# A change to a kernel

A Trainium2 kernel in Tile. Each change is traced through the code before it is run; then its result is given, and at the end why.

## The inputs

From the reference program:

~~~python
D_MODEL = 1024
BATCH = 1
SEQ = 1024
DEPTH = 1
HEAD_DIM = 64
GRID_W = 64
NA_HEADS = 8
NA_KH_MAX = 8
NA_KW = 16
NA_QCB = NA_KW
NA_SPAN = 2 * NA_KW
SW_HEADS = 8
SW_KV_HEADS = 2
SW_WINDOW = 128
SW_BLOCK = 128
T5_BUCKETS = 32
T5_MAX_DIST = 128
FFN_HIDDEN = -(-8 * D_MODEL // (3 * 256)) * 256
A_W = NA_HEADS * HEAD_DIM
B_QW = SW_HEADS * HEAD_DIM
B_KVW = SW_KV_HEADS * HEAD_DIM
IN_WIDTHS = [A_W, A_W, A_W, B_QW, B_KVW, B_KVW, D_MODEL, D_MODEL]
IN_WIDTH = sum(IN_WIDTHS)
IN_SPLITS = list(np.cumsum(IN_WIDTHS)[:-1])
RMS_EPS = 1e-6
NEG_INF = -1e30
kernel_name = "hybrid_natten_swa_gated_encoder_block"
_drawn_inputs = setup_inputs
def setup_inputs(seed: int = 0) -> dict:
    key = jax.random.key(seed)
    ks = jax.random.split(key, 18)
    f32 = jnp.float32
    def w(k, shape, fan_in):
        return jax.random.normal(k, shape, f32) * fan_in ** -0.5
    def gain(k, shape):
        return 1.0 + 0.05 * jax.random.normal(k, shape, f32)
    return {
        "x": jax.random.normal(ks[0], (BATCH, SEQ, D_MODEL), f32),
        "norm_mix": gain(ks[1], (DEPTH, D_MODEL)),
        "w_in": w(ks[2], (DEPTH, D_MODEL, IN_WIDTH), D_MODEL),
        "q_norm_a": gain(ks[3], (DEPTH, HEAD_DIM)),
        "k_norm_a": gain(ks[4], (DEPTH, HEAD_DIM)),
        "rpb_a": 0.1 * jax.random.normal(ks[5], (DEPTH, 2 * NA_KH_MAX - 1, 2 * NA_KW - 1, NA_HEADS), f32),
        "q_norm_b": gain(ks[6], (DEPTH, HEAD_DIM)),
        "k_norm_b": gain(ks[7], (DEPTH, HEAD_DIM)),
        "sink_b": 1.0 + 0.5 * jax.random.normal(ks[8], (DEPTH, SW_HEADS), f32),
        "t5_table": 0.1 * jax.random.normal(ks[9], (T5_BUCKETS, SW_HEADS), f32),
        "w_branch_a": w(ks[10], (DEPTH, A_W, D_MODEL), A_W),
        "w_branch_b": w(ks[11], (DEPTH, B_QW, D_MODEL), B_QW),
        "w_out": w(ks[12], (DEPTH, D_MODEL, D_MODEL), D_MODEL),
        "norm_ffn": gain(ks[13], (DEPTH, D_MODEL)),
        "w_gate": w(ks[14], (DEPTH, D_MODEL, FFN_HIDDEN), D_MODEL),
        "w_up": w(ks[15], (DEPTH, D_MODEL, FFN_HIDDEN), D_MODEL),
        "w_down": w(ks[16], (DEPTH, FFN_HIDDEN, D_MODEL), FFN_HIDDEN),
    }
def setup_inputs(seed=0):
    import zlib
    import numpy as np
    out = dict(_drawn_inputs(seed))
    spreads = {}
    factors = {'norm_mix': 5.489,
     'q_norm_a': 8.0,
     'k_norm_a': 8.0,
     'rpb_a': 6.878,
     'q_norm_b': 8.0,
     'k_norm_b': 8.0,
     'sink_b': 8.0,
     't5_table': 8.0,
     'norm_ffn': 6.508}
    for name, (base, spread) in spreads.items():
        noise = np.random.default_rng([zlib.crc32(name.encode()), seed]).standard_normal(out[name].shape)
        drawn = base * np.exp(spread * noise) if base else spread * noise
        out[name] = __import__('jax').numpy.asarray(drawn.astype(out[name].dtype))
    for name, factor in factors.items():
        out[name] = (out[name] * factor).astype(out[name].dtype)
    return out
~~~

## The kernel

This version passes the check below. Parts that the changes do not touch are left out, as marked.

~~~python
from contextlib import ExitStack
import numpy as np
import concourse.bass as bass
import concourse.tile as tile
from concourse import mybir
from concourse.masks import make_identity
from concourse._compat import with_exitstack
F32 = mybir.dt.float32
F32R = mybir.dt.float32r
AF = mybir.ActivationFunctionType
ALU = mybir.AluOpType
AX = mybir.AxisListType
T = 1024
D = 1024
FFN = 2816
HD = 64
NEG = -1e30
EPS = 1e-6
@with_exitstack
def block_kernel(ctx, tc, x, xt, small, w_in, rpb, t5, w_ba, w_bb, w_out, w_gate, w_up, w_down,
                 onehot, swmask, namask, out):
    nc = tc.nc
    P = 128
    cst = ctx.enter_context(tc.tile_pool(name="cst", bufs=1))
    big = ctx.enter_context(tc.tile_pool(name="big", bufs=1))
    wp = ctx.enter_context(tc.tile_pool(name="wp", bufs=1))
    hx = ctx.enter_context(tc.tile_pool(name="hx", bufs=1))
    psp = ctx.enter_context(tc.tile_pool(name="psp", bufs=1, space=bass.MemoryType.PSUM))
    drp = ctx.enter_context(tc.tile_pool(name="drp", bufs=1, space=bass.MemoryType.DRAM))
    ctx.enter_context(tc.manual_schedule(engines={mybir.EngineType.PE}))
    BANKS = {"pj": 3, "s": 2, "t": 2, "o": 1}
    RING = ("pj", "pj", "s", "s", "t", "t", "pj", "o")
    def bank(tag, name):
        return psp.tile([P, 512], F32, tag=tag, name=name, bufs=BANKS[tag])
    def f(ap):
        return ap.bitcast(F32)
    def split(hi, lo, src, eng=None, scale=None):
        if scale is None:
            a = nc.scalar.copy(hi, src)
            b = (eng or nc.vector).tensor_tensor(lo, src, f(hi), ALU.subtract)
        else:
            a = nc.scalar.activation(hi, src, AF.Copy, scale=scale)
            b = nc.vector.scalar_tensor_tensor(lo, src, scale, f(hi), op0=ALU.mult, op1=ALU.subtract)
        return a.ins, b.ins
    NWU = 8
    def w_hi(name):
        return wp.tile([P, 512], F32R, tag="whi", name=name + "h", bufs=NWU)
    def w_lo(name):
        return wp.tile([P, 512], F32R, tag="wlo", name=name + "l", bufs=NWU)
    def w_stage(name):
        return wp.tile([P, 1024], F32, tag="wst", name=name + "s", bufs=2)
    def slot_u(nm, dt=F32):
        return big.tile([P, T], dt, tag="U", name=nm, bufs=8)
    def slot_v(nm, dt=F32):
        return big.tile([P, T], dt, tag="V", name=nm, bufs=8)
    def operand(tag, nm):
        z = big.tile([P, 2, 512], F32R, tag=tag, name=nm, bufs=16 if tag == "H" else 8)
        return z[:, 0, :], z[:, 1, :]
    sum_rows = {}
    def load_pair(j, room, put):
        sum_rows[j] = [room(f"x{z}{j}") for z in "eo"]
        for a, z in enumerate(sum_rows[j]):
            put(z, xt[tok(2 * j + a), :])
    def dma(dst, src):
        tc.keep_in_program_order(nc.sync.dma_start(dst, src))
    def temp2(nm):
        return hx.tile([P, 1024], F32, tag="T", name=nm, bufs=2)
    def half_cols(h):
        return slice(h * 512, h * 512 + 512)
    def tok(t):
        return slice(t * P, (t + 1) * P)
    ident = cst.tile([P, P], F32, name="ident")
    make_identity(nc, ident)
    mhalf = cst.tile([P, 16], F32, name="mhalf")
    nc.gpsimd.memset(mhalf, -0.5)
    cols = cst.tile([P, 28], F32, name="cols")
# ... lines 77 to 81 left out
    ones = cst.tile([P, P], F32, name="ones")
# ... lines 83 to 89 left out
    rows_rs = cst.tile([P, 8], F32, name="rows_rs")
    rows_eps = cst.tile([P, 8], F32, name="rows_eps")
    wide_rs = [cst.tile([P, 512], F32, name=f"wide_rs{c}") for c in range(2)]
    def load_x(c, j, kk=None):
        r = slice(256 * j, 256 * j + 256) if kk is None else tok(2 * j + kk)
        dst = xts[c][j] if kk is None else xts[c][j][:, kk:kk + 1, :]
        nc.sync.dma_start(dst, xt[r, half_cols(c)].rearrange("(k p) t -> p k t", p=P))
    def feature(k, c):
        split(*h[k][c], xts[c][k // 2][:, k % 2, :], scale=gmix[:, k:k + 1])
    rows = {}
    def load_rows(t):
        rows[t] = slot_u(f"rows{t}")
        nc.sync.dma_start(rows[t], x[tok(t), :])
    def row_norm(c):
        d = slice(4 * c, 4 * c + 4)
        for t in range(4 * c, 4 * c + 4):
            nc.scalar.activation(rows[t], rows[t], AF.Square, accum_out=rows_rs[:, t:t + 1])
        nc.gpsimd.tensor_scalar(rows_rs[:, d], rows_rs[:, d], 1.0 / D, EPS, op0=ALU.mult, op1=ALU.add)
        nc.gpsimd.tensor_scalar(rows_eps[:, d], rows_rs[:, d], HD * EPS, 1.0, op0=ALU.mult, op1=ALU.mult)
        nc.gpsimd.tensor_tensor(rows_rs[:, d], rows_rs[:, d], mhalf[:, 0:4], ALU.pow)
    def wide_norm(c, ps):
        dg = wp.tile([P, 512], F32, tag="whi", name=f"diag{c}", bufs=NWU)
        for j in range(4):
            nc.vector.tensor_scalar_mul(dg[:, tok(j)], ident, rows_rs[:, 4 * c + j:4 * c + j + 1])
        for j in range(4):
            nc.tensor.matmul(ps[:, tok(j)], ones, dg[:, tok(j)], start=True, stop=True)
        nc.scalar.copy(wide_rs[c], ps)
    def load_small():
        nc.scalar.dma_start(cols, small)
        nc.vector.tensor_scalar_mul(nsink, nsink, -1.0)
        for b in "ab":
            nc.vector.tensor_scalar_mul(gk[b], gk[b], HD ** 0.5)
    warm = cst.tile([P, 1], F32, name="warm")
# ... lines 123 to 125 left out
    o_dram = drp.tile([8 * P, T], F32, name="o_dram")
    swe = drp.tile([8, 512], F32, name="swe")
    nae = drp.tile([64, 744], F32, name="nae")
    g_dram = drp.tile([32 * P, 512], F32, name="g_dram")
    y_dram = drp.tile([9 * P, 512], F32, name="y_dram")
    x1_dram = drp.tile([D, T], F32, name="x1_dram")
    f_dram = drp.tile([18 * P, 512], F32, name="f_dram")
    u_dram = drp.tile([77 * P, 512], F32, name="u_dram")
    vnat = drp.tile([2 * T, HD], F32, name="vnat")
    order = [("na", 0), ("sw", 0), ("na", 1), ("sw", 1), ("na", 2), ("na", 3)]
    def group_columns(kind, idx):
        if kind == "na":
            return ((128 * idx, 128), (512 + 128 * idx, 128), (1024 + 128 * idx, 128)), 2, 2
        return ((1536 + 256 * idx, 256), (2048 + 64 * idx, 64), (2176 + 64 * idx, 64)), 4, 1
    class GroupWeights:
        def __init__(self, gi, spare=()):
            self.gi, self.spare = gi, spare
            self.ranges = group_columns(*order[gi])[0]
            self.st, self.his, self.los = [], [], []
        def load(self, u):
            st = (self.spare[u - 2] if self.spare and u > 1 else w_stage(f"wg{self.gi}_{u}"))[:, :768]
            st = st.rearrange("p (k c) -> p k c", k=2)
            c0 = 0
            for off, w in self.ranges:
                nc.sync.dma_start(st[:, :, c0:c0 + w],
                                  w_in[0, u * 256:(u + 1) * 256, off:off + w].rearrange("(k p) c -> p k c", p=P))
                c0 += w
            self.st.append(st)
        def split(self, k):
            hi, lo = w_hi(f"wg{self.gi}_{k}"), w_lo(f"wg{self.gi}_{k}")
            split(hi[:, :384], lo[:, :384], self.st[k // 2][:, k % 2, :], nc.gpsimd if k % 2 and self.gi > 1 else nc.vector)
            self.his.append(hi)
            self.los.append(lo)
        def all(self):
            for u in range(4):
                self.load(u)
                self.split(2 * u)
                self.split(2 * u + 1)
            return self
# ... lines 165 to 167 left out
    def pop(pending):
        if pending:
            pending.pop(0)()
            if len(pending) == 1:
                pending.pop(0)()
    def projection(gi, weights, pending, after=None):
# ... lines 174 to 186 left out
        SIDES = [(slice(e * HD, e * HD + HD), slice(HD - e * HD, 2 * HD - e * HD)) for e in range(2)]
        def both(parts):
            if gi:
                for part in parts:
                    part()()
            else:
                for low in [part() for part in parts]:
                    low()
        def layout(s0):
            sw = kind == "sw"
            def rev_put(z, own, oth, src, g):
                if sw:
                    def to(z, rows):
                        return z[rows, :].rearrange("p (b r h x) -> p b r h x", b=8, r=2, h=2)[:, :, :, 1 - s0 // 4, :]
                    src = src.rearrange("p (b r x) -> p b r x", b=8, r=2)[:, :, ::-1, ::-1]
                else:
                    def to(z, rows):
                        return z[rows, s0 * P:(s0 + 4) * P].rearrange("p (b x) -> p b x", b=4)
                    src = src.rearrange("p (b x) -> p b x", b=4)[:, :, ::-1]
                hi_of, lo_of = to(z, own), to(z, oth)
                nc.scalar.activation(hi_of, src, AF.Copy, scale=g)
                return lambda: nc.vector.scalar_tensor_tensor(lo_of, src, g, f(hi_of), op0=ALU.mult, op1=ALU.subtract)
            def spot(tp, rows, j):
                return tp[rows, :].rearrange("p (r s c) -> p s r c", s=4, r=16)[:, j] if sw else tp[rows, tok(j)]
            def rows16(z):
                return z.rearrange("p (r x) -> p r x", r=16) if sw else z
            def put(z, rows):
                if not sw:
                    return z[rows, s0 * P:(s0 + 4) * P]
                return z[rows, :].rearrange("p (r h x) -> p r h x", r=16, h=2)[:, :, s0 // 4, :]
            def put_both(z, own, oth, src, g):
                nc.scalar.activation(put(z, own), rows16(src), AF.Copy, scale=g)
                return lambda: nc.vector.scalar_tensor_tensor(put(z, oth), rows16(src), g, f(put(z, own)),
                                                              op0=ALU.mult, op1=ALU.subtract)
            def pair(p_):
                tq = bank("pj" if gi or not s0 else "t", f"tq{gi}_{s0}_{p_}")
                for j in range(4):
                    nc.tensor.transpose(spot(tq, slice(0, P), j), qns[s0 + j][:, tok(p_)], ident)
                both([lambda e=e, own=own, oth=oth: rev_put(q[2 * p_ + e], own, oth, tq[own, :], gq[b][own, :])
                      for e, (own, oth) in enumerate(SIDES)])
            def keys():
                tk = bank("pj" if gi else "o", f"tk{gi}_{s0}")
                for j in range(4):
                    nc.tensor.transpose(spot(tk, slice(0, nk * HD), j), qns[s0 + j][:, nq * HD:nqk], ident)
                both([lambda e=e, own=own, oth=oth: put_both(k1[e], own, oth, tk[own, :], gk[b][own, :])
                      for e, (own, oth) in enumerate(SIDES[:nk])])
                for e, (own, oth) in enumerate(SIDES[:nk]):
                    for c in ([slice(0, T)] if s0 and kind == "sw" else
                              [slice(s0 * P, s0 * P + 512)] if kind == "na" else []):
                        nc.sync.dma_start(f(k2[e][oth, c]), f(k1[e][own, c]))
                        nc.sync.dma_start(f(k2[e][own, c]), f(k1[e][oth, c]))
            def done():
                if s0 == 4:
                    if late_v:
                        split(v[0][:, :, 0, :], v[0][:, :, 1, :], late_v.pop())
                    ready.add(gi)
            return [keys] + [lambda p_=p_: pair(p_) for p_ in range(nq // 2)] + [done]
        def multiply(ps, t, k):
            lh, ll = (z[:, tok(t % 4)] for z in h[k][t // 4])
            nc.tensor.matmul(ps[:, :384], lh, his[k][:, :384], start=(k == 0), stop=False)
            nc.tensor.matmul(ps[:, :384], lh, los[k][:, :384], start=False, stop=False)
            nc.tensor.matmul(ps[:, :384], ll, his[k][:, :384], start=False, stop=(k == 7))
        def finish(tiles):
            n, t0 = len(tiles), tiles[0][0]
            ss = ap.tile([P, 16], F32, tag="ss", name=f"ss{gi}_{t0}", bufs=4)[:, :n * nh]
            norms = ss.rearrange("p (t h) -> p t h", h=nh)
            for i, (t, ps) in enumerate(tiles):
                qn = ap.tile([P, 320], F32, tag="qn", name=f"qn{gi}_{t}", bufs=7)
# ... lines 255 to 264 left out
            for t, ps in tiles:
# ... lines 266 to 269 left out
                else:
                    vs = ap.tile([P, HD], F32, tag="vs", name=f"vs{gi}_{t}", bufs=2)
# ... lines 272 to 327 left out
    def load_units(nm, src, n):
        st = w_stage(nm).rearrange("p (k c) -> p k c", c=P)
        nc.sync.dma_start(st[:, :n, :], src.rearrange("(k p) c -> p k c", p=P))
        blocks = []
        for u in range(n // 4):
            hi, lo = w_hi(f"{nm}_{u}"), w_lo(f"{nm}_{u}")
            split(hi, lo, st[:, 4 * u:4 * u + 4, :].rearrange("p k c -> p (k c)"))
            blocks += [(hi[:, tok(kk)], lo[:, tok(kk)]) for kk in range(4)]
        return blocks
    def product(ps, blocks, moving):
        n = len(blocks)
        for k, ((wh, wl), (mh, ml)) in enumerate(zip(blocks, moving)):
            nc.tensor.matmul(ps, wh, mh, start=(k == 0), stop=False)
            nc.tensor.matmul(ps, wh, ml, start=False, stop=False)
            nc.tensor.matmul(ps, wl, mh, start=False, stop=(k == n - 1))
            yield 0.648
    def run(gen):
        for _ in gen:
            pass
    def gate_weights(br, d):
        off = (2304, 3328)[br] + d * P
        return load_units(f"wg{br}{d}", w_in[0, :, off:off + P], 8)
    def gate_rows(d, br, half):
        row = (4 * d + 2 * br + half) * P
        return g_dram[row:row + P, :]
    def plain_gate(d, br, wg, step=None, room=()):
        for half in range(2):
            pg = bank("pj", f"pg{d}_{br}_{half}")
            for k, cost in enumerate(product(pg, wg, [h[k][half] for k in range(8)])):
                if step:
                    step(half, k)
                yield cost
            raw = room[half] if room else wp.tile([P, 512], F32, tag=("whi", "wlo")[half],
                                                  name=f"graw{d}_{br}_{half}", bufs=NWU)
            nc.vector.tensor_mul(raw, pg, wide_rs[half])
            nc.sync.dma_start(gate_rows(d, br, half), raw)
# ... lines 364 to 371 left out
            def step(half, k):
                if i == 0 and not half and k in (1, 4):
                    wide_norm(k // 4, bank("pj", f"wide{k}"))
                if i == 1 and not half and k in (0, 4):
                    load_pair(k // 4, slot_v, dma)
                if (half, k) == (0, 7):
                    step.next = gate_weights(*todo[i + 1][::-1])
                if (half, k) in ((0, 6), (1, 3), (2, 1)):
                    pop(pending)
# ... lines 381 to 390 left out
    with tc.tile_pool(name="at", bufs=1) as ap:
        att["pool"] = ap
        def window_table():
            oh = ap.tile([P, 512], F32, tag="bias", name="oh", bufs=2)
            swm = ap.tile([P, 512], F32, tag="bias", name="swm", bufs=2)
            t5s = ap.tile([P, 8], F32, name="t5s")
            nc.scalar.dma_start(oh[:32, :], onehot)
            nc.scalar.dma_start(swm[:8, :], swmask)
            nc.scalar.dma_start(t5s[:32, :], t5)
            yield
            pe = bank("t", "pswe")
            nc.tensor.matmul(pe[:8, :], t5s[:32, :8], oh[:32, :], start=True, stop=True)
            nc.vector.tensor_add(swm[:8, :], pe[:8, :], swm[:8, :])
            nc.sync.dma_start(swe, swm[:8, :])
        def load_tables():
            for h in range(8):
                src = rpb[h:h + 1, :, :]
                nc.sync.dma_start(nae[8 * h:8 * h + 8, :].rearrange("p (a b) -> p a b", b=24),
                                  bass.AP(src.tensor, src.offset, [[1, 8], [31, 31], [1, 24]]))
        def load_bias(hd):
            kind, h = hd["kind"], hd["h"]
            bt = hd["table"] = ap.tile([P, 768], F32, tag="bias", name=f"b{kind}{h}", bufs=2)
            if kind == "sw":
                src = swe[h:h + 1, 0:384]
                nc.sync.dma_start(bt[:, :384], bass.AP(src.tensor, src.offset, [[1, P], [1, 384]]))
                return
            hd["raw"] = ap.tile([P, 384], F32, tag="braw", name=f"br{kind}{h}", bufs=1)
            src = nae[8 * h:8 * h + 1, 0:384]
            nc.sync.dma_start(hd["raw"], bass.AP(src.tensor, src.offset, [[24, 16], [744, 8], [1, 384]]))
            nc.sync.dma_start(bt, namask)
        def bias_table(hd):
            bt = hd["table"]
            if hd["kind"] == "sw":
                return lambda qb: bt[:, 128:384] if qb == 0 else (bt[:, 0:256] if qb == 7 else bt[:, 0:384])
            v = hd["raw"].rearrange("p (a d b) -> p d a b", a=16, d=3)
            for o in (0, 384):
                ins = nc.vector.tensor_add(
                    bt[:, o:o + 384].rearrange("p (d a b) -> p d a b", d=3, a=16), v,
                    bt[:, o:o + 384].rearrange("p (d a b) -> p d a b", d=3, a=16))
                if hd is not heads[0]:
                    tc.keep_in_program_order(ins)
            return lambda qb: bt[:, 512:768] if qb == 0 else (bt[:, 384:640] if qb == 7 else bt[:, 0:384])
        heads = []
        for gi, (kind, idx) in enumerate(order):
# ... lines 435 to 438 left out
        def scores(hd, qb):
# ... lines 440 to 448 left out
            E = ap.tile([P, 388], F32, tag="E", name="E" + nm_, bufs=5)
            nm = ap.tile([P, 2], F32, tag="nm", name="nm" + nm_, bufs=5)
# ... lines 451 to 462 left out
        def flip(hd, kb):
# ... lines 464 to 470 left out
            ph = ap.tile([P, 384], F32R, tag="ph", name="ph" + nm_, bufs=4)
            pl = ap.tile([P, 384], F32R, tag="pl", name="pl" + nm_, bufs=4)
# ... lines 473 to 475 left out
        def store_half(hd, half):
            gi, e = hd["gi"], hd["hl"] % 2
            pair = (gi, hd["hl"] // 2)
            if pair not in of_tiles:
                of_tiles[pair] = ap.tile([P, T], F32, tag="of", name=f"of{gi}_{hd['hl']}", bufs=1)
            of = of_tiles[pair]
            own, oth = slice(e * HD, e * HD + HD), slice(HD - e * HD, 2 * HD - e * HD)
            O = hd["O"][half]
            if hd["kind"] == "na":
                dst, sh = of[own, half_cols(half)], lambda z: z
            else:
                dst = of[own, :].rearrange("p (s r c) -> p r s c", r=16, s=8)[:, 8 * half:8 * half + 8]
                sh = lambda z: z.rearrange("p (r s c) -> p r s c", r=8, s=8)
            nc.scalar.copy(dst, sh(O[oth, :]))
            nc.vector.tensor_add(dst, sh(O[own, :]), dst)
# ... lines 491 to 513 left out
        def fill(target):
            done_chunks[0] = max(done_chunks[0], target)
            while done_chunks[1] < done_chunks[0]:
                if next(fill_it, None) is None:
                    done_chunks[1] = 1 << 30
                done_chunks[1] += 1
# ... lines 520 to 522 left out
        LT, LP = 3, 5
# ... lines 524 to 588 left out
    ORDER = (1, 5, 6, 2, 7, 3, 4)
    FIRST = (1, 2, 5, 6, 7, 3, 4)
    EARLY = (1, 2, 3, 5, 6, 7, 4)
    LAST2 = (1, 5, 6, 7, 3, 2, 4)
    hp = ctx.enter_context(tc.tile_pool(name="hp", bufs=1, reuse_waits="tile"))
    LO, HI = half_cols(0), half_cols(1)
    def scratch(nm):
        return hp.tile([P, 512], F32, tag="S", name=nm, bufs=2)
    def weight_sum(nm):
        return hp.tile([P, 512], F32, tag="ws", name=nm, bufs=6)
    def scratch2(nm):
        return hp.tile([P, 1024], F32, tag="e4", name=nm, bufs=4)
    def w_stage2(nm):
        return hp.tile([P, 1024], F32, tag="wf", name=nm, bufs=2)
    def halves(z):
        return z[:, LO], z[:, HI]
    def two(z, n=4):
        z = z[:, :2 * n * P].rearrange("p (j a c) -> p a j c", a=2, c=P)
        return [z[:, 0], z[:, 1]]
    def in_turn(*gens):
        gens = list(gens)
        while gens:
            gens = [g for g in gens if next(g, gens) is not gens]
    def bank_sets():
        return [{b: bank(t, f"bank{b}{i}") for b, t in zip("XYVZ", tags)}
                for i, tags in enumerate((("s", "pj", "s", "pj"), ("t", "pj", "t", "o")))]
    chain = []
    def in_chain(hi, lo, src, sums=lambda: None):
        with ExitStack() as line:
            for ins in chain:
                line.enter_context(tc.issue_after(ins))
            sums()
            chain[:] = split(hi, lo, src)
    class Seven:
        turn = 0
        def __init__(self, nm, a, n, mv, sets, early=False):
            self.nm, self.n, self.mv, self.early = nm, n, mv, early
            self.banks = sets[Seven.turn % 2]
            Seven.turn += 1
            (a11, a12), (a21, a22) = a
            s = [None] + [weight_sum(f"s{i}{nm}")[:, :n * P].rearrange("p (j c) -> p j c", c=P) for i in range(1, 5)]
            self.sums = {1: (s[1], a21, a22, ALU.add), 2: (s[2], a11, s[1], ALU.subtract),
                         3: (s[3], a21, a11, ALU.subtract), 4: (s[4], a12, s[2], ALU.add)}
            self.src = {1: a11, 2: a12, 3: s[4], 4: a22, 5: s[1], 6: s[2], 7: s[3]}
            self.parts = {}
        def add_up(self, *which):
            for i in which:
                if i in self.sums:
                    nc.vector.tensor_tensor(*self.sums.pop(i))
        def prepare(self, p):
            if p not in self.parts:
                hi, lo = self.parts[p] = w_hi(f"{self.nm}_{p}"), w_lo(f"{self.nm}_{p}")
                in_chain(*(z[:, :self.n * P].rearrange("p (j c) -> p j c", c=P) for z in (hi, lo)), self.src[p],
                         lambda: self.add_up(*{5: (1,), 6: (1, 2), 7: (3,), 3: (1, 2, 4)}.get(p, ())))
            return self.parts[p]
        def step(self, p):
            hi, lo = self.prepare(p)
            z = {1: "X", 2: "X", 5: "V", 6: "Z" if self.early else "Y", 3: "Y"}.get(p, "Z")
            ps = self.banks[z]
            for j in range(self.n):
                bh, bl = self.mv[p][j]
                first, end = j == 0 and (p in (1, 5) or self.early and p == 3), j == self.n - 1
                nc.tensor.matmul(ps, hi[:, tok(j)], bh, start=first, stop=False, skip_group_check=True)
                nc.tensor.matmul(ps, hi[:, tok(j)], bl, start=False, stop=False, skip_group_check=True)
                nc.tensor.matmul(ps, lo[:, tok(j)], bh, start=False, stop=end, skip_group_check=True)
            if p == 1 or p == 6 and not self.early:
                nc.scalar.copy(self.banks["Z" if self.early or p == 6 else "Y"], ps)
# ... lines 656 to 672 left out
        def rest(self, b21):
            self.update({2: (b21, self.gb), 4: (self.t4, None)})
            if self.gb is None:
                nc.vector.tensor_tensor(self.t4, b21, self.t2, ALU.add)
            else:
                nc.vector.scalar_tensor_tensor(self.t4, b21, self.gb, self.t2, op0=ALU.mult, op1=ALU.add)
            return self
# ... lines 680 to 683 left out
    def gate_loads(d):
        st = [w_stage(f"ga{d}"), w_stage2(f"gb{d}")]
        for br in range(2):
            off = (2304, 3328)[br] + d * P
            (nc.sync.dma_start if d < 4 else dma)(st[br].rearrange("p (k c) -> p k c", c=P),
                w_in[0, :, off:off + P].rearrange("(k p) c -> p k c", p=P))
        return Seven(f"g{d}", [two(z) for z in st], 4, mv, sets, early=d < 4)
    def gate_pair(d, order, then={}):
# ... lines 692 to 694 left out
        def out(br, half, dst, src):
            nc.vector.tensor_mul(dst, src, wide_rs[half])
            dma(gate_rows(d, br, half), dst)
        for p in order:
            s.prepare(p) if d > 3 else None
        for p in order:
# ... lines 701 to 715 left out
            elif p == 4:
                out(1, 0, gb[:, LO], z)
            then.get(p, lambda: None)()
            yield
    sets = bank_sets()
# ... lines 721 to 748 left out
    def load_o(r0, half):
        for r in range(r0, r0 + 4):
            o_rows[r, half] = hi, lo = operand("H", f"o{r}_{half}")
            dma(f(lo), o_dram[tok(r), half_cols(half)])
            split(hi, lo, f(lo))
    wb, sgs = {}, {}
    def load_branch(d):
        st = w_stage(f"wb{d}")
        for br in (1, 0):
            dma(st[:, half_cols(br)].rearrange("p (k c) -> p k c", c=P),
                (w_ba, w_bb)[br][0, :, tok(d)].rearrange("(k p) c -> p k c", p=P))
        for br in (1, 0):
            hi, lo = w_hi(f"wb{br}{d}"), w_lo(f"wb{br}{d}")
            in_chain(hi, lo, st[:, half_cols(br)])
            wb[d, br] = [(hi[:, tok(k)], lo[:, tok(k)]) for k in range(4)]
    def load_sg(d, half):
        for br in (1, 0):
            z = sgs[d, half, br] = weight_sum(f"sg{d}_{half}_{br}")
            dma(z, gate_rows(d, br, half))
    def prefetch(d):
        if d < 8:
            pairs[d] = gate_loads(d)
        else:
            load_branch(d - 8)
    def gates(d, order, then={}):
        return gate_pair(d, order, {order[3]: lambda: prefetch(d + 2)} | then)
    in_turn(gates(2, EARLY), gates(3, EARLY))
    for d in range(4, 6):
        run(gates(d, ORDER))
    run(gates(6, ORDER, {4: lambda: load_o(4, 0)}))
    def behind_two():
        load_branch(1)
        load_o(4, 1)
    def behind_three():
        load_sg(0, 0)
        load_o(0, 1)
    run(gate_pair(7, ORDER, {5: lambda: load_o(0, 0), 2: behind_two, 3: behind_three}))
    sets = bank_sets()
    my = {}
    for p, tag in ((1, "U"), (5, "U"), (6, "V"), (2, "V")):
        my[p] = [None] * 4
    def out_loads(i):
        st = [w_stage(f"wo{i}_0"), w_stage2(f"wo{i}_1")]
        for a in range(2):
            dma(st[a].rearrange("p (k c) -> p k c", c=P),
                w_out[0, :, tok(2 * i + a)].rearrange("(k p) c -> p k c", p=P))
        return Seven(f"o{i}", [two(z) for z in st], 4, my, sets)
    turns = [(2 * j + e, half) for j in range(4) for half in range(2) for e in range(2)]
    y = {}
    for n, (d, half) in enumerate(turns):
        j, c = d // 2, half_cols(half)
        if half == 0:
            y[d] = scratch2(f"y{d}")
        if n + 1 < len(turns):
            load_sg(*turns[n + 1])
        for br in (1, 0):
            sg = sgs[d, half, br]
            nc.scalar.activation(sg, sg, AF.Sigmoid)
        for br in (1, 0):
            pb = bank(RING[(2 * n + 1 - br) % 8], f"pb{d}_{br}_{half}")
            sg = sgs[d, half, br]
            run(product(pb, wb[d, br], [o_rows[4 * br + r, half] for r in range(4)]))
            if br:
                nc.vector.tensor_mul(y[d][:, c], pb, sg)
            else:
                nc.vector.tensor_mul(sg, pb, sg)
                nc.vector.tensor_add(y[d][:, c], y[d][:, c], sg)
        if half == 0:
            p = 2 if d % 2 else 1
            my[p][j] = operand("U" if p == 1 else "V", f"y{p}_{j}")
            split(*my[p][j], y[d][:, c])
            if j < 3:
                load_branch(d + 2)
            elif d == 7:
                my[7], my[3] = ([operand("H", f"y{p}_{i}") for i in range(4)] for p in (7, 3))
                for m, q in enumerate((7, 3)):
                    for i in range(3):
                        hi, lo = my[q][i]
                        row = (3 * m + i) * P
                        dma(f(lo), y_dram[row:row + P, :])
                        split(hi, lo, f(lo))
        elif d % 2:
            (b11, b12), (b21, b22) = halves(y[d - 1]), halves(y[d])
            t = TokenSums(f"y{j}", b11, b12, b22).rest(b21)
            for p in (5, 6):
                my[p][j] = operand("U" if p == 5 else "V", f"y{p}_{j}")
                split(*my[p][j], t[p][0])
            for m, p in enumerate((7, 3, 4)):
                row = (3 * m + j) * P
                if j < 3:
                    dma(y_dram[row:row + P, :], t[p][0])
        if n == len(turns) - 2:
            pairs = {i: out_loads(i) for i in range(2)}
    my[4] = [operand("H", f"y4_{j}") for j in range(4)]
    for q in (7, 3, 4):
        for i in range(4) if q == 4 else (3,):
            hi, lo = my[q][i]
            if i < 3:
                row = (6 + i) * P
                dma(f(lo), y_dram[row:row + P, :])
            split(hi, lo, f(lo) if i < 3 else t[q][0])
    NF = FFN // P
    hid = {}
    def prefetch_ffn(i):
        if i >= NF:
            return prefetch_down(i - NF)
        st = [w_stage(f"wg{i}_"), w_stage2(f"wu{i}_")]
        for t, w in zip(st, (w_gate, w_up)):
            dma(t.rearrange("p (k c) -> p k c", c=P), w[0, :, tok(i)].rearrange("(k p) c -> p k c", p=P))
        hid[i] = Seven(f"f{i}", [two(z) for z in st], 4, mx, sets)
    CHUNKS = ((0, 4), (4, 4), (8, 3))
    downs = {}
    def prefetch_down(b):
        if b > 11:
            return
        k0, n = CHUNKS[b // 4]
        i = b % 4
        st = w_stage(f"wda{b}"), w_stage2(f"wdb{b}")
        src = w_down[0, 2 * k0 * P:2 * (k0 + n) * P, 2 * i * P:2 * (i + 1) * P]
        src = src.rearrange("(j a p) c -> a p j c", a=2, p=P)
        ks = [t[:, :256 * n].rearrange("p (j c) -> p j c", c=256) for t in st]
        for a in range(2):
            dma(ks[a], src[a])
        downs[b] = Seven(f"d{b}", [[z[:, :, tok(r)] for z in ks] for r in range(2)], n, mx, sets)
    mx = {1: [operand("H", f"f1_{j}") for j in range(4)]}
    r = {}
    def out_row(i, a):
        r[i, a] = scratch2(f"r{i}_{a}")
        dma(r[i, a], xt[tok(2 * i + a), :])
    for i in range(2):
        for a in range(2):
            out_row(i, a)
    both_sums = wide_rs
    raw_t = {}
    BACK = (5, 6, 7, 3, 2, 4)
    def kept(n, j):
        return j == 3 or j == 2 and n < 3
    def fetch(*what):
        for n, j in what:
            mx.setdefault(BACK[n], {})[j] = operand("UUVVHH"[n], f"f{BACK[n]}_{j}")
            if not kept(n, j):
                row = (3 * n + j) * P
                dma(f(mx[BACK[n]][j][1]), f_dram[row:row + P, :])
    def feed(*what):
        for n, j in what:
            hi, lo = mx[BACK[n]][j]
            src, scale = raw_t[j][BACK[n]]
            split(hi, lo, src if kept(n, j) else f(lo), scale=scale)
    def prepare_ffn(*what):
        for i, p in what:
            hid[i].prepare(p)
    def add_up_ffn(*which):
        for i in range(2):
            hid[i].add_up(*which)
    def out_pair(i, order, then={}):
        s = pairs[i]
        ra = r[i, 0], r[i, 1]
        x, y, v, z = (s.banks[b] for b in "XYVZ")
        ga, gb = (gffn[:, 2 * i + a:2 * i + a + 1] for a in range(2))
        behind = 4 if i == 1 else 3
        def done(a, half, bank_):
            c = half_cols(half)
            nc.vector.tensor_add(ra[a][:, c], bank_, ra[a][:, c])
            dma(x1_dram[tok(2 * i + a), c], ra[a][:, c])
        def squares(a, half):
            c = half_cols(half)
            if i or (a, half) not in ((0, 0), (1, 1)):
                sq = scratch(f"sq{i}_{a}_{half}")
                nc.scalar.activation(sq, ra[a][:, c], AF.Square)
                return lambda: nc.vector.tensor_add(both_sums[half], both_sums[half], sq)
            nc.scalar.activation(both_sums[half], ra[a][:, c], AF.Square)
            return lambda: None
        late = []
        for p in order:
            s.step(p)
            if p == 2:
                done(0, 0, x)
                split(*mx[1][i], ra[0][:, LO], scale=ga)
                late.append(squares(0, 0))
            elif p == 5:
                for a in range(2):
                    nc.vector.tensor_add(ra[a][:, HI], v, ra[a][:, HI])
            elif p == 7:
                done(1, 1, z)
                late.append(squares(1, 1))
            elif p == 3:
                done(0, 1, y)
            if p == behind:
                t = raw_t[i] = TokenSums(f"x{i}", ra[0][:, LO], ra[0][:, HI], ra[1][:, HI], ga, gb)
                if i == 3:
                    add_up_ffn(2)
                    feed((0, 3), (1, 3))
                    prepare_ffn((0, 6), (1, 6))
            if p == 3:
                late.append(squares(0, 1))
            elif p == 4:
                done(1, 0, z)
                t.rest(ra[1][:, LO])
                if i < 3:
                    for n, q in enumerate(BACK):
                        row = (3 * n + i) * P
                        if not kept(n, i):
                            dma(f_dram[row:row + P, :], t[q][0])
                late.append(squares(1, 0))
            while late and (i < 3 or p != 2):
                late.pop(0)()
            then.get(p, lambda: None)()
            yield p
    def prefetch_out(i):
        pairs[i] = out_loads(i)
    for p in FIRST:
        for i in range(2):
            pairs[i].prepare(p)
    in_turn(*(out_pair(i, FIRST, {7: lambda i=i: prefetch_out(i + 2),
                                  4: lambda i=i: None if i else (out_row(2, 0), out_row(2, 1))}) for i in range(2)))
    for p in ORDER:
        pairs[2].prepare(p)
    run(out_pair(2, ORDER, {5: lambda: out_row(3, 0), 6: lambda: out_row(3, 1), 2: lambda: prefetch_ffn(0)}))
    change = ExitStack()
    def begin():
        prepare_ffn((0, 1))
        prefetch_ffn(1)
        change.enter_context(tc.manual_schedule(engines={mybir.EngineType.Activation, mybir.EngineType.DVE}))
    for p in ORDER:
        pairs[3].prepare(p)
    begin()
    run(out_pair(3, ORDER, {
        1: lambda: fetch((0, 0), (0, 1), (0, 2), (0, 3)),
        5: lambda: (fetch((1, 0), (1, 1), (1, 2), (1, 3)), feed((0, 2), (0, 0), (0, 1))),
        6: lambda: (hid[0].add_up(1), fetch((2, 0), (2, 1), (2, 2), (2, 3)), feed((1, 2), (1, 0)), prepare_ffn((0, 5))),
        2: lambda: fetch((3, 0), (3, 1), (3, 2), (3, 3)),
        7: lambda: (hid[1].add_up(1), prepare_ffn((1, 1)), feed((1, 1), (2, 2), (2, 0)), prepare_ffn((1, 5))),
        4: lambda: (add_up_ffn(3), feed((2, 3), (2, 1)), fetch(*((n, j) for n in (4, 5) for j in range(4)))),
    }))
    mv = mx
    rsb = wide_rs
    def ffn_norm(half, ss):
        for j in range(4):
            nc.tensor.matmul(ss[:, j:j + 1], both_sums[half][:, tok(j)], ones[:, 0:1], start=True, stop=True)
        rs = hp.tile([P, 4], F32, tag="rs", name=f"rs{half}", bufs=2)
        nc.vector.tensor_scalar(rs, ss[:, 0:4], 1.0 / D, EPS, op0=ALU.mult, op1=ALU.add)
        nc.gpsimd.tensor_tensor(rs, rs, mhalf[:, 0:4], ALU.pow)
        return rs
    def diagonal(half, rs):
        dg = scratch(f"dg{half}")
        for j in range(4):
            nc.vector.tensor_scalar_mul(dg[:, tok(j)], ident, rs[:, j:j + 1])
        return dg
    def spread_norm(half, dg, rb):
        for j in range(4):
            nc.tensor.matmul(rb[:, tok(j)], ones, dg[:, tok(j)], start=True, stop=True)
        nc.scalar.copy(rsb[half], rb)
    def gated(dst, src, half):
        nc.vector.tensor_mul(dst, src, rsb[half])
        nc.scalar.activation(dst, dst, AF.Silu)
        nc.vector.tensor_mul(dst, dst, rsb[half])
    us = {}
    def hidden(i, order=ORDER):
        s = hid[i]
        sg_lo, sg_hi = halves(scratch2(f"sg{i}"))
        p5, c22 = halves(scratch2(f"p5{i}"))
        y, z, v = (s.banks[b] for b in "YZV")
        for p in order:
            s.step(p)
            if p == 2:
                gated(sg_lo, s.banks["X"], 0)
            elif p == 5:
                nc.scalar.copy(p5, v)
            elif p == 7:
                nc.vector.tensor_add(c22, z, p5)
            elif p == 3:
                nc.vector.tensor_add(sg_hi, y, p5)
                gated(sg_hi, sg_hi, 1)
            elif p == 4:
                u = us[i] = big.tile([P, T], F32, tag="H", name=f"uT{i}", bufs=16)
                nc.vector.tensor_mul(u[:, LO], z, sg_lo)
                nc.vector.tensor_mul(u[:, HI], c22, sg_hi)
                if i % 2:
                    keep(i // 2, us[i - 1], u)
            if p == order[3]:
                prefetch_ffn(i + 2)
            yield p
    def keep(k, u0, u1):
        (b11, b12), (b21, b22) = halves(u0), halves(u1)
        t = TokenSums(f"u{k}", b11, b12, b22).rest(b21)
        for n, p in enumerate(ORDER):
            row = (7 * k + n) * P
            nc.sync.dma_start(u_dram[row:row + P, :], t[p][0])
    ga, gb = (hidden(i, LAST2) for i in range(2))
    def both_blocks():
        next(ga)
        next(gb)
    both_blocks()
    for i, g in enumerate((ga, gb)):
        prepare_ffn((i, 7))
        next(g)
    add_up_ffn(4)
    feed(*((3, j) for j in range(4)))
    for i, g in enumerate((ga, gb)):
        prepare_ffn((i, 3))
        next(g)
    rs = [ffn_norm(half, sets[half]["V"]) for half in range(2)]
    feed(*((4, j) for j in range(4)))
    dg = [diagonal(half, rs[half]) for half in range(2)]
    both_blocks()
    prepare_ffn((0, 2), (1, 2))
    for half in range(2):
        spread_norm(half, dg[half], sets[half]["V"])
    feed(*((5, j) for j in range(4)))
    change.close()
    in_turn(ga, gb)
    for i in range(2, NF - 2):
        run(hidden(i))
    in_turn(*(hidden(i) for i in (NF - 2, NF - 1)))
    acc = [big.tile([P, T], F32, tag="H", name=f"acc{m}", bufs=16) if m < 4 else scratch2(f"acc{m}")
           for m in range(8)]
    for m in range(8):
        dma(acc[m], x1_dram[tok(m), :])
    for ch, (k0, n) in enumerate(CHUNKS):
        for q, p in enumerate(ORDER):
            for j in range(n):
                hi, lo = mv[p][j]
                row = (7 * (k0 + j) + q) * P
                nc.sync.dma_start(f(lo), u_dram[row:row + P, :])
                split(hi, lo, f(lo))
        def down(i):
            s = downs[4 * ch + i]
            for p in ORDER:
                s.step(p)
                for z, m, h in {2: ("X00",), 5: ("V01", "V11"), 7: ("Z11",), 3: ("Y01",), 4: ("Z10",)}.get(p, ()):
                    m, c = 2 * i + int(m), half_cols(int(h))
                    nc.vector.tensor_add(acc[m][:, c], s.banks[z], acc[m][:, c])
                    if ch == 2 and p != 5:
                        nc.sync.dma_start(out[tok(m), c], acc[m][:, c])
                if p == 2:
                    prefetch_down(4 * ch + i + 2)
                yield
        for i in (0, 2):
            in_turn(down(i), down(i + 1))
def _shape_constants():
    i = np.arange(511)
    rel = i - 255
    n = np.abs(rel)
    large = 8 + (np.log(np.maximum(n, 1) / 8) / np.log(128 / 8) * 8).astype(np.int32)
    bucket = (rel > 0) * 16 + np.where(n < 8, n, np.minimum(large, 15))
    onehot = np.zeros((32, 512), np.float32)
    onehot[bucket, i] = 1.0
    swmask = np.zeros((8, 512), np.float32)
    swmask[:, :511][:, n > 128] = NEG
    q = np.arange(128)
    r, c = q // 8, q % 8
    row0 = np.clip(r - 4, 0, 8)
    rows_ok = (r[None, :] >= row0[:, None]) & (r[None, :] < row0[:, None] + 8)
    tiles = []
    for s, edge in ((3, False), (3, True)):
        win = np.clip(8 * s + c - 8, 0, 48)
        for d in (-1, 0, 1):
            col = 8 * (s + d) + c
            ok = rows_ok & (((col[None, :] >= win[:, None]) & (col[None, :] < win[:, None] + 16)) | edge)
            tiles.append(np.where(ok, 0.0, NEG).astype(np.float32))
    return onehot, swmask, np.ascontiguousarray(np.concatenate(tiles, axis=1)[::-1])
_INS = ["x", "xt", "small", "w_in", "rpb_a", "t5_table", "w_branch_a", "w_branch_b", "w_out",
        "w_gate", "w_up", "w_down"]
def _small(inputs):
    parts = [np.asarray(inputs["norm_mix"])[0].reshape(8, 128).T]
    for name in ("q_norm_a", "k_norm_a", "q_norm_b", "k_norm_b"):
        parts.append(np.tile(np.asarray(inputs[name])[0], 2)[:, None])
    parts.append(np.broadcast_to(np.asarray(inputs["sink_b"]), (128, 8)))
    parts.append(np.asarray(inputs["norm_ffn"])[0].reshape(8, 128).T)
    return np.concatenate(parts, axis=1)
def kernel(**inputs):
    import concourse.bacc as _bacc
    from concourse.bass_utils import run_bass_kernel_spmd as _run
    nc = _bacc.Bacc("TRN2", target_bir_lowering=False, num_devices=1, dynamic_dma_scratch_size=1024)
    arrays, args = {}, []
    def add(name, a):
        a = np.ascontiguousarray(a)
        arrays[f"in_{name}_dram"] = a
        args.append(nc.dram_tensor(f"in_{name}_dram", a.shape, mybir.dt.from_np(a.dtype), kind="ExternalInput").ap())
    for name in _INS:
        a = _small(inputs) if name == "small" else np.asarray(inputs["x" if name == "xt" else name])
        if name in ("x", "xt"):
            a = a[0].reshape(16, 8, 8, D).transpose(1, 0, 2, 3).reshape(T, D)
        if name == "xt":
            a = a.T
        if name == "rpb_a":
            padded = np.zeros((8, 31, 31), a.dtype)
            padded[:, 8:23, :] = a[0].transpose(2, 0, 1)
            a = padded
        add(name, a)
    for name, a in zip(("onehot", "swmask", "namask"), _shape_constants()):
        add(name, a)
    args.append(nc.dram_tensor("out_0_dram", (D, T), F32, kind="ExternalOutput").ap())
    with tile.TileContext(nc, schedule_with_timeline_sim=True) as tc:
        block_kernel(tc, *args)
    r = _run(nc, [arrays], core_ids=[0])
    o = r.results[0]["out_0_dram"].T
    return np.ascontiguousarray(o.reshape(8, 16, 8, D).transpose(1, 0, 2, 3).reshape(1, T, D))
~~~

## The check

Each version is built for the chip and then run in the instruction-level simulator with its race detector on. The run must end, and the outputs must be finite and agree with the reference within bounds. A version can fail by a data race, a semaphore race, a deadlock, NaN or inf, wrong values, a read of memory that it has not written, or a refusal by the build. The simulator fills memory that was never written with NaN and refuses most reads of bytes that still belong to an earlier tile. Tile gives a tile its slot at its first write; tiles of one tag take their slots in the order in which the code first writes them, while other ready work may be reordered; a deadlock over slots is found when the kernel is built.

## Change 1, to the kernel above

~~~diff
--- before.py
+++ after.py
@@ -977,8 +977,8 @@
         5: lambda: (fetch((1, 0), (1, 1), (1, 2), (1, 3)), feed((0, 2), (0, 0), (0, 1))),
         6: lambda: (hid[0].add_up(1), fetch((2, 0), (2, 1), (2, 2), (2, 3)), feed((1, 2), (1, 0)), prepare_ffn((0, 5))),
         2: lambda: fetch((3, 0), (3, 1), (3, 2), (3, 3)),
-        7: lambda: (hid[1].add_up(1), prepare_ffn((1, 1)), feed((1, 1), (2, 2), (2, 0)), prepare_ffn((1, 5))),
-        4: lambda: (add_up_ffn(3), feed((2, 3), (2, 1)), fetch(*((n, j) for n in (4, 5) for j in range(4)))),
+        7: lambda: (hid[1].add_up(1), prepare_ffn((1, 1)), feed((1, 1)), prepare_ffn((1, 5))),
+        4: lambda: fetch(*((n, j) for n in (4, 5) for j in range(4))),
     }))
     mv = mx
     rsb = wide_rs
@@ -1039,6 +1039,8 @@
         next(ga)
         next(gb)
     both_blocks()
+    add_up_ffn(3)
+    feed(*((2, j) for j in range(4)))
     for i, g in enumerate((ga, gb)):
         prepare_ffn((i, 7))
         next(g)
~~~

### Trace

1. The diff, hunk by hunk.
 - Hunk 1, entry 7 of `out_pair(3, ORDER, ...)`: `feed((1, 1), (2, 2), (2, 0))` becomes `feed((1, 1))`. This touches the operands `mx[7][2]` and `mx[7][0]` (tag V) and their sources.
 - Hunk 1, entry 4: loses `add_up_ffn(3)` (tag ws) and `feed((2, 3), (2, 1))`; the fetch of n = 4, 5 stays (tag H).
 - Hunk 2: after the first `both_blocks()`, adds `add_up_ffn(3)` and `feed` of (2, 0) to (2, 3).

2. Is `mx[7]` fed before it is multiplied? `LAST2 = (1, 5, 6, 7, 3, 2, 4)`. The first `both_blocks()` runs p = 1, the loop with `prepare_ffn((i, 7))` runs p = 5, the loop with `prepare_ffn((i, 3))` runs p = 6, and the next `both_blocks()` runs p = 7. The new feed precedes all but p = 1, and `self.mv[p][j]` there reads `mx[1]`. The operand order closes this.

3. Is `s[3]` ready for `prepare(7)`? `add_up_ffn(3)` pops `sums[3]` for both blocks before `prepare_ffn((i, 7))`. The ws first writes remain s1, s1, s2, s2, s3, s3, then s4 twice; p = 1 writes no ws tile. Their relative order is unchanged, and this closes.

4. Tag V has eight slots. First writes: (2,0), (2,1) by DMA at p = 6; (3,0) to (3,2) by DMA at p = 2; then (2,2), (2,3), (3,3) by splits. That makes eight tiles over the eight of `my[6]` and `my[2]`, whose last readers are steps 6 and 2 of `out_pair(3)`. The later splits find room.

5. Can the p = 1 steps of `hidden` wait on the moved feeds? Step 1 needs `mx[1]`, whose last split is at p == 2 of `out_pair(3)`, and parts prepared in `begin()` and entry 7. ACT's copy into bank Y waits only on those matmuls. No wait on these operands returns to the feed.

6. What do the moved feeds read? `kept(n, j)` is `j == 3 or j == 2 and n < 3`. So (2,0) and (2,1) read `f(lo)`, filled from `f_dram`. But (2,2) reads `raw_t[2][7]`, a tile of `TokenSums("x2", ...)`, and (2,3) reads `raw_t[3][7]`. A raw source must stay in its SBUF slot until its split has run.

7. What is written between the old and the new place of the (2,2) split? After entry 7 comes p = 3, where `behind` is 3 for i = 3: `t = raw_t[i] = TokenSums(f"x{i}", ra[0][:, LO], ...)`. So the sums of x3 are now made before the split that reads x2's sum for product 7. In the earlier order (0,2), (1,2), (2,2) were all fed in entries 5, 6, 7, each before p = 3. That matches the `n < 3` in `kept`: exactly the three sums of x2 consumed before x3's sums remain in SBUF, while (3,2), fed later, goes through DRAM.

8. Do x3's sums need x2's slots? The body of `TokenSums` is partly left out, so its tag is not printed. Among printed two-half allocators, `temp2` has `tag="T"`, `bufs=2`, [P, 1024], and no printed line calls it. Two of its tiles hold four half-width sums, the count this scheme needs (t1 to t4, with `self.t2` and `self.t4` visible). The alternatives are tight: e4 has four slots, held by r[2,0], r[2,1], r[3,0], r[3,1] when x2's sums are made; S has two slots of 512, used by `squares`; ws has six, with s1 of both blocks and the coming s2 and s3 counting to six. No printed tag offers room for two complete sets of sums at once.

9. If x3 reuses x2's slots, does the wait close a cycle? `change.enter_context(tc.manual_schedule(engines={... Activation, ... DVE}))` was entered in `begin()`, so both engines keep code order until `change.close()`. DVE's sums for x3 wait for the release of x2's product-7 sum. Its readers are the ACT instruction and the DVE instruction of the split, the latter behind the x3 sums on DVE. The DVE instruction waits for one queued behind it. ACT's half also sits behind `squares` and the p = 1 copies. No reordering can help.

10. The (2,3) delay: its source is held past p = 1 of `hidden`, and the next `TokenSums` is in `keep(0, ...)`, after `change.close()`. This place is harmless.

11. Weighing: operand values, V and ws orders come out sound. The decisive place is the (2,2) feed crossing the x3 sums while ACT and DVE are held in code order. The slot tag rests on an unprinted line, but the capacity of the printed tags and the `kept` rule point to reuse. The forecast is a slot deadlock found at the build.

Verdict before the run: it deadlocks (chance of passing: 17 in 100).

### Result

The version deadlocked.

~~~text
DeadlockException: Deadlock detected!
Tile tbx3_8065 (needed by I-8070, InstTensorScalarPtr from kernel.py::672) is waiting for a slot of tag 'T' of pool 'hx' (bufs=2); all of that tag's slots are held by tax3_8064, tbx2_7847.
If the tiles on a line above must be live at the same time, raise bufs= for their tag or give some of them another tag.
  line 1144, in kernel: with tile.TileContext(nc, schedule_with_timeline_sim=True) as tc:
~~~

## Trying a fix

Steps 7 to 9 found it: `tbx3_8065` waits in tag 'T' (bufs=2), held by `tax3_8064` and `tbx2_7847`, because the moved (2, 2) split still reads an x2 sum. Only that feed must precede p = 3; the other moved work can stay late.

~~~diff
--- before.py
+++ after.py
@@ -978,5 +978,5 @@
         6: lambda: (hid[0].add_up(1), fetch((2, 0), (2, 1), (2, 2), (2, 3)), feed((1, 2), (1, 0)), prepare_ffn((0, 5))),
         2: lambda: fetch((3, 0), (3, 1), (3, 2), (3, 3)),
-        7: lambda: (hid[1].add_up(1), prepare_ffn((1, 1)), feed((1, 1)), prepare_ffn((1, 5))),
+        7: lambda: (hid[1].add_up(1), prepare_ffn((1, 1)), feed((1, 1), (2, 2)), prepare_ffn((1, 5))),
         4: lambda: fetch(*((n, j) for n in (4, 5) for j in range(4))),
     }))
@@ -1041,5 +1041,5 @@
     both_blocks()
     add_up_ffn(3)
-    feed(*((2, j) for j in range(4)))
+    feed(*((2, j) for j in (0, 1, 3)))
     for i, g in enumerate((ga, gb)):
         prepare_ffn((i, 7))
~~~

The last split of an x2 sum again precedes the x3 sums, so tag T can free its slot. The V writes keep the order (2, 2), (2, 3), (3, 3). The late (2, 3) source holds x3 sums only until before `keep(0, ...)`. All four operands are ready before p = 7. A second wait through the weight sums or banks hidden by the first fault is the small remaining risk. Chance of passing: 92 in 100.

The patched version passed the check.

The pass confirms that with (2, 2) fed in entry 7 the x3 sums get their slots. It does not prove the late `add_up_ffn(3)` or the late feed of (2, 0), (2, 1) and (2, 3) alone, since they ran together, and the patched version was not run on a chip. The patch cures the fault for the check and adds no further order. It gives up one part of the change, the delay of (2, 2).

## Why change 1 failed

A tile's slot is free for another tile of its tag only after its last access, here by its last reader. So where that reader and the first write of the tile that takes the slot are on one engine held in code order, the reader must be written first. The release on the last reader is Tile's rule, and the held order comes from `begin()`. Before the change, entry 7 placed the (2, 2) split ahead of p = 3, where `behind` is 3 and the next sums are made.

On a chip. The build stops while the instructions are being ordered, so no program exists and nothing reaches a chip.

The trace in hindsight. Steps 6, 7 and 9 decided it: the raw source of (2, 2), the x3 sums at p = 3, and code order on both engines. Step 8 inferred reuse from the printed tags, because the body of `TokenSums` is left out; the message confirms the tag, and adds that only the second x3 tile had to wait, since the first already had a slot. Step 10 is borne out: the patched version keeps (2, 3) late and passes. Steps 2 to 4 are consistent with that pass, which keeps the other moved feeds. Step 5 goes too far with "only": the copy into bank Y must also wait for the earlier read of that bank in `done(0, 1, y)`. That read is written before the copy and before the x3 sums, so it adds no wait on the feed. Whether product 7 takes the form of `split` with a scale, and that its sum lies in `tbx2`, rest on the left-out body of `TokenSums`. As `feed` calls them, both forms of `split` read `src` once on ACT and once on DVE, so the cycle is the same.

To carry over. When a consumer is moved later on engines held in code order, find the tag of its source tile and check whether the next user of that slot is now written ahead of it.
